# A change to a kernel

A Trainium2 kernel in raw Bass. Each change is traced through the code before it is run; then its result is given, and at the end why.

## The inputs

From the reference program:

~~~python
D_MODEL = 1024
BATCH = 1
SEQ = 256
DEPTH = 2
DEC_BATCH = 8
DEC_SEQ = 1
PAST_LEN = 2048
PAGE_SIZE = 128
N_LAYERS_A = (DEPTH + 1) // 2
N_LAYERS_B = DEPTH // 2
DN_HEADS = 8
DN_DK = 128
DN_DV = 128
DN_QK_W = DN_HEADS * DN_DK
DN_V_W = DN_HEADS * DN_DV
CONV_WIDTH = 4
CONV_CH = 2 * DN_QK_W + DN_V_W
CHUNK = 64
POOL_WINDOWS = (2, 4, 8, 16)
POOL_GROUPS = len(POOL_WINDOWS)
POOL_W = D_MODEL
POOL_GW = POOL_W // POOL_GROUPS
POOL_BUF = max(POOL_WINDOWS) - 1
N_MEM = 256
X_HEADS = 4
X_DH = 128
X_W = X_HEADS * X_DH
D_FF = 2816
N_EXPERTS = 8
TOP_K = 2
D_FF_EXPERT = 3584
A_IN_W = CONV_CH + DN_V_W + 2 * DN_HEADS + X_W
A_MIX_W = DN_V_W + X_W
B_IN_W = POOL_W + X_W
B_MIX_W = POOL_W + X_W
EPS = 1e-6
kernel_name = "hybrid_deltanet_pool_memxattn_decode_step"
_drawn_inputs = setup_inputs
def setup_inputs(seed: int = 0) -> dict:
    key = jax.random.key(seed)
    ks = iter(jax.random.split(key, 40))
    def nrm(shape, scale):
        return jax.random.normal(next(ks), shape, jnp.float32) * scale
    def gain(shape):
        return 1.0 + nrm(shape, 0.1)
    na, nb = N_LAYERS_A, N_LAYERS_B
    return {
        'x_prompt': nrm((BATCH, SEQ, D_MODEL), 1.0),
        'x_sample': nrm((DEC_BATCH, DEC_SEQ, D_MODEL), 1.0),
        'state_dn': nrm((na, DEC_BATCH, DN_HEADS, DN_DK, DN_DV), 0.1),
        'state_dn_conv': nrm((na, DEC_BATCH, CONV_WIDTH - 1, CONV_CH), 1.0),
        'state_pool': nrm((nb, DEC_BATCH, POOL_BUF, POOL_W), 1.0),
        'cache_mem_k': nrm((DEPTH, DEC_BATCH, N_MEM, X_HEADS, X_DH), 1.0),
        'cache_mem_v': nrm((DEPTH, DEC_BATCH, N_MEM, X_HEADS, X_DH), 1.0),
        'mem_prompt': nrm((BATCH, N_MEM, D_MODEL), 1.0),
        'a_norm1': gain((na, D_MODEL)),
        'a_w_in': nrm((na, D_MODEL, A_IN_W), D_MODEL ** -0.5),
        'a_conv_w': nrm((na, CONV_WIDTH, CONV_CH), CONV_WIDTH ** -0.5),
        'a_a_log': jnp.log(jax.random.uniform(next(ks), (na, DN_HEADS), jnp.float32, 1.0, 16.0)),
        'a_dt_bias': -4.0 + nrm((na, DN_HEADS), 0.5),
        'a_o_norm': gain((na, DN_DV)),
        'a_w_out': nrm((na, A_MIX_W, D_MODEL), A_MIX_W ** -0.5),
        'a_norm2': gain((na, D_MODEL)),
        'a_ffn_wi': nrm((na, D_MODEL, 2 * D_FF), D_MODEL ** -0.5),
        'a_ffn_wo': nrm((na, D_FF, D_MODEL), D_FF ** -0.5),
        'b_norm1': gain((nb, D_MODEL)),
        'b_w_in': nrm((nb, D_MODEL, B_IN_W), D_MODEL ** -0.5),
        'b_pool_w': nrm((nb, POOL_GROUPS, POOL_GW, POOL_GW), POOL_GW ** -0.5),
        'b_pool_scale': gain((nb, POOL_W)),
        'b_w_out': nrm((nb, B_MIX_W, D_MODEL), B_MIX_W ** -0.5),
        'b_norm2': gain((nb, D_MODEL)),
        'b_router': nrm((nb, D_MODEL, N_EXPERTS), D_MODEL ** -0.5),
        'b_moe_wi': nrm((nb, N_EXPERTS, D_MODEL, 2 * D_FF_EXPERT), D_MODEL ** -0.5),
        'b_moe_wo': nrm((nb, N_EXPERTS, D_FF_EXPERT, D_MODEL), D_FF_EXPERT ** -0.5),
        'm_norm': gain((DEPTH, D_MODEL)),
        'm_w_k': nrm((DEPTH, D_MODEL, X_W), D_MODEL ** -0.5),
        'm_w_v': nrm((DEPTH, D_MODEL, X_W), D_MODEL ** -0.5),
        'final_norm': gain((D_MODEL,)),
    }
def setup_inputs(seed=0):
    import zlib
    import numpy as np
    out = dict(_drawn_inputs(seed))
    spreads = {}
    factors = {}
    for name, (base, spread) in spreads.items():
        noise = np.random.default_rng([zlib.crc32(name.encode()), seed]).standard_normal(out[name].shape)
        drawn = base * np.exp(spread * noise) if base else spread * noise
        out[name] = __import__('jax').numpy.asarray(drawn.astype(out[name].dtype))
    for name, factor in factors.items():
        out[name] = (out[name] * factor).astype(out[name].dtype)
    return out
~~~

## The kernel

This version passes the check below. Parts that the changes do not touch are left out, as marked.

~~~python
from contextlib import ExitStack
import numpy as np
import concourse.bass as bass
from concourse import mybir
F32 = mybir.dt.float32
F32R = mybir.dt.float32r
I32 = mybir.dt.int32
ALU = mybir.AluOpType
ACT = mybir.ActivationFunctionType
AX = mybir.AxisListType.X
P = 128
D = 1024
KD = D // P
SEQ, NS = 256, 8
T = SEQ + NS
H = 8
NCH = SEQ // P
CW = 4
CT = 24
PRE = CW - 1 + SEQ + CW * NS
ACTW = PRE - (CW - 1)
S0 = SEQ + CW - 1
XH = 4
NM = 256
MT = NM // P
BH = NS * XH
DBH = NS * H
FF = 2816
FT = FF // P
E = 8
FE = 3584
FCN = FE // 512
KE = FE // P
C = P
ROUNDS = -(-T // C)
PW = 15
PCOL = PW + SEQ + (PW + 1) * NS
EPS = 1e-6
DCH = 2048
DRAW = 2
DSET = 2
ARENA = DRAW * DCH + DSET * 2 * DCH
WREG = 28672
PERX = 42
NUP, NDOWN = 28, 14
XCH = 2048
XRAW = 7
XSET = 3
assert PERX % XRAW == 0 and PERX % XSET == 0
TURNED = {4 * f + 10: f for f in range(FE // 512 - 1)} | {32: FE // 512 - 1}
NLVL = 7
KINDS = [("mkv", 8, 2048, True), ("a_in", 18, 2048, True), ("kc0", 4, 2048, False), ("vc0", 4, 2048, False),
# ... lines 53 to 55 left out
DENSE = [(kind, i) for kind, n, _, _ in KINDS for i in range(n)]
ND = len(DENSE)
AT = {c: n for n, c in enumerate(DENSE)}
WIDTH = {kind: w for kind, _, w, _ in KINDS}
SPLIT = {kind: x for kind, _, _, x in KINDS}
HALVED = [n for n, (kind, _) in enumerate(DENSE) if SPLIT[kind]]
TURN = {n: q for q, n in enumerate(HALVED)}
RUN = {n: ("mkv", "a_in").count(k) or 2 * ("a_out", "wi", "wo", "b_in").count(k) or 3 for n, (k, _) in enumerate(DENSE)}
CHUNKS = {"aout": "a_out", "wo": "wo", "bout": "b_out"}
CIDENT, CTRI, CSTRI, CNEG, CLVL = 0, P, 2 * P, 3 * P, 4 * P
CIOTA = CLVL + NLVL * P
CTIE = CIOTA + P
CINV = CTIE + E * E
CN = CINV + 4 * 16
GA1, GA2, GB1, GB2, GFIN, GM0, GM1, GPS = (8 * i for i in range(8))
GON = 64
GTAP = 65
GALOG = GTAP + CT * CW
GDT = GALOG + H
GN = GDT + H
def build(nc, ins, outs):
    ctx = ExitStack()
    with ctx:
        def sb(name, n, dt=F32):
            return ctx.enter_context(nc.sbuf_tensor(name, [P, n], dt))
        def sem(name):
            return ctx.enter_context(nc.semaphore(name))
# ... lines 83 to 87 left out
        epsc = sb("epsc", 1)
        pick = sb("pick", 31)
        small = sb("small", 840)
        nsteps_i = sb("nsteps_i", 1, I32)
# ... lines 92 to 95 left out
        def at(name, off, n, dt):
            return nc.alloc_sbuf_tensor_at(name, [P, n], dt, offset=base + 4 * off)
# ... lines 98 to 106 left out
        PP = [ctx.enter_context(nc.psum_tensor(f"PP{i}", [P, 1024], F32)) for i in range(4)]
        def bank(b):
            return PP[b // 2][:, (b % 2) * 512:(b % 2) * 512 + 512]
# ... lines 110 to 113 left out
        iota = consts[:, CIOTA:CIOTA + P]
        h = hbuf[:, :].rearrange("p (k t) -> p k t", k=KD)
        u = ubuf[:, :].rearrange("p (k t) -> p k t", k=KD)
        def cut(buf, at, n):
            return buf[:, at:at + n]
# ... lines 119 to 125 left out
        memh = [at(f"memh{i}", arena + 4096 * i, 2048, F32R) for i in range(2)]
        meml = [at(f"meml{i}", arena + 4096 * i + 2048, 2048, F32R) for i in range(2)]
# ... lines 128 to 135 left out
        GEN = 1056 + 3168 + 4 * 1024 + 648 + 8100
        gbase = (nc.sbuf_base + 63) // 64 * 64
        sb("activations", GEN + 32)
        def gat_(name, off, n, dt=F32):
            return nc.alloc_sbuf_tensor_at(name, [P, n], dt, offset=gbase + 4 * off)
# ... lines 141 to 151 left out
        SC = 8968
        SCN = GEN - SC
        memT = cut(gen, 1056, KD * NM).rearrange("p (k t) -> p k t", k=KD)
        sq = cut(gen, SC, KD * T)
        rt = cut(gen, SC + 2112, 264)
        rs = cut(gen, SC + 2376, 264)
        memn = [cut(gen, SC + 2640 + 2048 * i, 2048).rearrange("p (k t) -> p k t", k=KD) for i in range(2)]
# ... lines 159 to 170 left out
        DS = SC + 4096
# ... lines 172 to 196 left out
        disp = cut(gen, 13312, 384).rearrange("p (t c) -> p t c", t=3)
# ... lines 198 to 205 left out
        NSTX = (ROUNDS + 1) * E
        posx = cut(ring, tail + 608, NSTX * 3).rearrange("p (s t) -> p s t", t=3)
# ... lines 208 to 228 left out
        def s(name):
            if name not in names:
                names[name] = sem(name)
            return names[name]
        block = ctx.enter_context(nc.Block())
        def read_by(n):
            kind, i = DENSE[n]
            return {"mkv": ("mkv_mm", 2 * (i + 1)), "a_in": ("ain_mm", 2 * (i + 1)),
                    "kc0": ("cache_mm", i + 1), "vc0": ("cache_mm", i + 5),
                    "a_out": ("aout_mm", i + 1), "wi": ("wi_mm", i + 1), "wo": ("wo_mm", i + 1),
                    "b_in": ("bin_mm", 2 * (i + 1)), "pool": ("pm_mm", 8),
                    "kc1": ("cache_mm", i + 9), "vc1": ("cache_mm", i + 13), "b_out": ("bout_mm", i + 1)}[kind]
        def arrived(eng, n):
            eng.wait_ge(slot_loaded[n % DRAW], 16 * (n // DRAW + 1))
            return draw[n % DRAW][:, 0:WIDTH[DENSE[n][0]]]
        def halves(n):
            q, w = TURN[n], WIDTH[DENSE[n][0]]
            return dhi[q % DSET][:, 0:w], dlo[q % DSET][:, 0:w]
        def dense_high(a, n):
            x, q = arrived(a, n), TURN[n]
            if q >= DSET:
                name, count = read_by(HALVED[q - DSET])
                a.wait_ge(s(name), count)
            a.activation(halves(n)[0], x, ACT.Copy).then_inc(s("d_hi"), 1)
        def dense_low(v, n):
            v.wait_ge(s("d_hi"), TURN[n] + 1)
            high, low = halves(n)
            v.tensor_tensor(low, draw[n % DRAW][:, 0:WIDTH[DENSE[n][0]]], high.bitcast(F32), ALU.subtract)\
                .then_inc(s("d_lo"), 1)
        wi_e = ins["wi_e"].rearrange("e (k p) n -> e p k n", p=P)
        wo_e = ins["wo_e"].rearrange("e (k p) n -> e p k n", p=P)
        def expert_source(e, c):
            if c < NUP:
                col = (c // 2 % 2) * FE + (c // 4) * 512
                k = 4 * (c % 2)
                return wi_e[bass.ds(e, 1), :, k:k + 4, col:col + 512].rearrange("e p k n -> p (e k) n")
            k = 2 * (c - NUP)
            return wo_e[bass.ds(e, 1), :, k:k + 2, :].rearrange("e p k n -> p (e k) n")
        def as_chunk(buf, c):
            return buf.rearrange("p (k n) -> p k n", n=512 if c < NUP else D)
        def raw_of(c):
            return cut(raw, (c % XRAW) * XCH, XCH)
        def new_state(v, g):
            v.wait_ge(s("sd_outer"), g + 1)
            for x in range(4):
                sl = state[:, (4 * g + x) * P:(4 * g + x + 1) * P]
                ins_ = v.scalar_tensor_tensor(out=sl, in0=sl, scalar=sgb[:, 4 * g + x:4 * g + x + 1],
                                              in1=bank(2 + g % 2)[:, x * P:(x + 1) * P], op0=ALU.mult, op1=ALU.add)
            ins_.then_inc(s("state_new"), 1)
        @block.sync
        def _(sp):
# ... lines 280 to 299 left out
            def load(e, c, before):
                before()
                sp.dma_start(as_chunk(raw_of(c), c), expert_source(e, c)).then_inc(raw_loaded[c % XRAW], 16)
            def step(e, after, st):
                for c in range(XSET, PERX):
                    load(e, c, lambda: sp.wait_ge(s("w_lo"), st * PERX + (c - XRAW + 1)))
                for c in range(XSET):
                    load(after, c, lambda: sp.wait_ge(s("w_lo"), st * PERX + (PERX + c - XRAW + 1)))
            sp.wait_ge(s("wo_mm"), KD)
            for c in range(PERX + XSET):
                load(c // PERX, c % PERX, lambda: sp.wait_ge(s("w_lo"), c - XRAW + 1) if c >= XRAW else None)
            with sp.Fori(1, E - 1) as e:
                step(e, e + 1, e)
            step(E - 1, 0, E - 1)
            sp.wait_ge(s("steps_known"), 1)
            n_rounds = sp.value_load(nsteps_i[0:1, 0:1], min_val=1, max_val=ROUNDS)
            with sp.If(n_rounds > 1):
# ... lines 317 to 326 left out
        def _(pool):
            pool.memset(ones[:, :], 1.0).then_inc(s("ones_set"), 1)
            pool.memset(epsc[:, :], EPS).then_inc(s("ones_set"), 1)
            pool.memset(pick[:, 0:15], 0.0).then_inc(s("ones_set"), 1)
            pool.memset(pick[:, 16:31], 0.0).then_inc(s("ones_set"), 1)
            pool.memset(pick[:, 15:16], 1.0).then_inc(s("ones_set"), 1)
            def store(dst, src):
                pool.dma_start(dst, src).then_inc(s("outputs_stored"), 16)
            pool.wait_ge(s("mem_kv"), 16)
            for l in range(2):
# ... lines 337 to 360 left out
        def _(a):
            own = [0]
            def link(ins_):
                own[0] += 1
                ins_.then_inc(s("act_own"), 1)
                a.wait_ge(s("act_own"), own[0])
            def norm(i, src, n, ready, scale, eps_in=epsc, sqb=None, rtb=None):
                sqb = sq if sqb is None else sqb
                rtb = rt if rtb is None else rtb
                for k in range(KD):
                    ready(k)
                    a.activation(sqb[:, k * n:(k + 1) * n], src[:, k, :], ACT.Square).then_inc(s("norm_sq"), 1)
                a.wait_ge(s("norm_ss"), i + 1)
                a.activation(rtb[:, 0:n], bank(0)[:, 0:n], ACT.Sqrt, bias=epsc[:, 0:1], scale=scale)\
                    .then_inc(s("norm_rt"), 1)
            a.wait_ge(s("ones_set"), 2)
            a.wait_ge(s("gains_loaded"), 16)
            def high(dst, src, n, tiles, ready):
                for k in tiles:
                    ready(k)
                    a.activation(dst[:, k * n:(k + 1) * n], src[:, k, :], ACT.Copy).then_inc(s("m_hi"), 1)
            def next_high(n):
                q = TURN[n] + DSET
                if q < len(HALVED) and RUN[HALVED[q]] == RUN[n]:
                    dense_high(a, HALVED[q])
            norm(0, memT, NM, lambda k: a.wait_ge(s("mem_loaded"), 16), 1.0 / D)
            dense_high(a, 0)
            high(memh[0], memn[0], NM, range(KD), lambda k: a.wait_ge(s("norm_u"), k + 1))
            dense_high(a, 1)
            high(memh[1], memn[1], NM, range(KD), lambda k: a.wait_ge(s("norm_u"), KD + k + 1))
            for g in range(16):
                l, i = g // 8, g % 8
                a.wait_ge(s("mkv_mm"), g + 1)
                if i < 4:
                    a.activation(mk[l][:, i * NM:(i + 1) * NM], bank(i)[:, 0:NM], ACT.Copy).then_inc(s("mem_kv"), 1)
                else:
                    half, x = (i - 4) // 2, i % 2
                    a.activation(mv[l][:, x * 512 + half * 256:x * 512 + half * 256 + 256], bank(i)[:, 0:256], ACT.Copy)\
                        .then_inc(s("mem_kv"), 1)
                if g == 3:
                    for k in range(KD):
                        a.wait_ge(s("x_loaded"), 16)
                        a.activation(sq[:, k * T:(k + 1) * T], h[:, k, :], ACT.Square).then_inc(s("norm_sq"), 1)
                if g == 5:
                    a.wait_ge(s("norm_rs"), 1)
                    a.wait_ge(s("norm_ss"), 2)
                    a.activation(rt[:, 0:T], bank(0)[:, 0:T], ACT.Sqrt, bias=epsc[:, 0:1], scale=1.0 / D)\
                        .then_inc(s("norm_rt"), 1)
                if g == 9:
                    high(uh[0], u, T, range(KD), lambda k: a.wait_ge(s("norm_u"), 2 * KD + k + 1))
                if i % 2:
                    next_high(g // 2)
            a.wait_ge(s("ba_mm"), 1)
            a.wait_ge(s("gba_zero"), 1)
            a.activation(gba[:, 0:2, :], bank(1)[:, 0:32].rearrange("p (t c) -> p t c", t=2), ACT.Copy).then_inc(s("gba_out"), 1)
            a.activation(gba[0:NS, 2, :], bank(1)[0:NS, 32:48], ACT.Copy).then_inc(s("gba_out"), 1)
            a.wait_ge(s("gba_out"), 2)
            a.activation(gb, gba[:, :, 0:8], ACT.Exp, scale=-1.0).then_inc(s("gate_exp"), 1)
            a.activation(gea, gains[:, GALOG:GALOG + H], ACT.Exp).then_inc(s("gate_exp"), 1)
            a.wait_ge(s("gate_ax"), 1)
            link(a.activation(ge, gax, ACT.Exp, scale=-1.0))
            a.activation(gl, ge, ACT.Ln, bias=ones[:, 0:1]).then_inc(s("gate_exp"), 1)
            a.wait_ge(s("convbuf_loaded"), 16)
            smp = pre[:, :, CW - 1 + SEQ:PRE].rearrange("p m (b j) -> p m b j", j=CW)
# ... lines 425 to 427 left out
            def silu_of(m):
                a.wait_ge(s("conv_done"), m + 1)
                a.activation(act[:, m, :], act[:, m, :], ACT.Silu).then_inc(s("conv_silu"), 1)
            for t in range(36):
# ... lines 432 to 444 left out
                if 0 <= t - 9 < 2 * H:
                    a.wait_ge(s("conv_silu"), t - 8)
                    a.activation(sqq[:, (t - 9) * ACTW:(t - 8) * ACTW], act[:, t - 9, :], ACT.Square).then_inc(s("l2_sq"), 1)
            a.wait_ge(s("l2_mm"), 1)
            a.activation(l2root[0:2 * H, :], bank(4)[0:2 * H, 0:ACTW], ACT.Sqrt, bias=epsc[0:2 * H, 0:1]).then_inc(s("head_rt"), 1)
            a.wait_ge(s("coef_dif"), 1)
            for dst, src in ((ceG, cG), (ctail, cdl), (ceGl, cgt[:, 0:16]), (sgb[:, 0:64], sgt[:, 0:64])):
                a.activation(dst, src, ACT.Exp).then_inc(s("coef_exp"), 1)
            def attention(l, between=lambda: None):
                Pr = Pr_of[l]
                a.wait_ge(s("diag_zero"), 1)
# ... lines 456 to 484 left out
            for c in range(NCH):
                a.wait_ge(s("dl_neg"), c + 1)
                for x in range(H):
                    a.activation(DTb[:, x * P:(x + 1) * P], MLb[:, x * P:(x + 1) * P], ACT.Exp,
                                 bias=cnG[:, c * H + x:c * H + x + 1]).then_inc(s("dl_dt"), 1)
                a.activation(Xb, PP[0][:, :], ACT.Exp).then_inc(s("dl_eg"), 1)
                for lv in range(1, NLVL + 1):
# ... lines 492 to 511 left out
            for x in range(H):
                a.activation(sq[:, x * T:(x + 1) * T], cat[:, x, :], ACT.Square).then_inc(s("on_sq"), 1)
            a.wait_ge(s("on_mm"), 1)
            a.activation(rt[0:H, :], bank(0)[0:H, 0:T], ACT.Sqrt, bias=epsc[0:H, 0:1], scale=1.0 / P).then_inc(s("head_rt"), 1)
# ... lines 516 to 522 left out
            def residual_norm(i, name, last):
                for t in range(KD + 1):
                    if t < KD:
                        for n in last(t):
                            next_high(n)
                    if t:
                        a.wait_ge(s(f"{name}_h"), t)
                        a.activation(sq[:, (t - 1) * T:t * T], h[:, t - 1, :], ACT.Square).then_inc(s("norm_sq"), 1)
                a.wait_ge(s("norm_ss"), i + 1)
                a.activation(rt[:, 0:T], bank(0)[:, 0:T], ACT.Sqrt, bias=epsc[:, 0:1], scale=1.0 / D).then_inc(s("norm_rt"), 1)
# ... lines 533 to 558 left out
            def pooled():
                a.wait_ge(s("pm_mm"), 8)
                for t in range(8):
                    a.activation(cat[:, t, :], bank(t)[:, 0:T], ACT.Copy, scale=gains[:, GPS + t:GPS + t + 1])\
                        .then_inc(s("pm_cat"), 1)
# ... lines 564 to 570 left out
            for t in range(KD - DSET):
                next_high(AT["b_out", t])
            norm(4, h, T, lambda k: a.wait_ge(s("bout_h"), k + 1), 1.0 / D, sqb=fsq, rtb=frt)
            a.wait_ge(s("outputs_stored"), 32)
            def halve(c, st, again=0):
                a.wait_ge(raw_loaded[c % XRAW], st * (16 * PERX // XRAW) + (16 * (PERX // XRAW * again + c // XRAW + 1)))
                q = c + PERX * again - XSET
                if q >= 0:
                    name, n = ("up_mm", NUP) if q < NUP else ("down_mm", NDOWN)
                    a.wait_ge(s(name), st * n + ((q if q < NUP else q - NUP) + 1))
                a.activation(whi[c % XSET][:, :], raw_of(c), ACT.Copy).then_inc(s("w_hi"), 1)
# ... lines 582 to 594 left out
            def slots():
                a.activation(xsh[:, :], PP[1][:, :], ACT.Copy).then_inc(s("xs_hi"), 1)
            a.wait_ge(s("gat_mm"), 1)
            slots()
            a.wait_ge(s("steps_known"), 1)
            n_rounds = a.value_load(nsteps_i[0:1, 0:1], min_val=1, max_val=ROUNDS)
            with a.Fori(0, n_rounds * E) as st:
# ... lines 602 to 624 left out
        def _(v):
            own = [0]
            def link(ins_):
                own[0] += 1
                ins_.then_inc(s("dve_own"), 1)
                v.wait_ge(s("dve_own"), own[0])
            m_lo = [0]
            def low(dst, high_, src, n, k):
                m_lo[0] += 1
                v.wait_ge(s("m_hi"), m_lo[0])
                v.tensor_tensor(dst[:, k * n:(k + 1) * n], src[:, k, :], high_[:, k * n:(k + 1) * n].bitcast(F32), ALU.subtract)\
                    .then_inc(s("m_lo"), 1)
            def next_low(n):
                q = TURN[n] + DSET
                if q < len(HALVED) and RUN[HALVED[q]] == RUN[n]:
                    dense_low(v, HALVED[q])
            def norm(i, src, n, dsts, rtb=None, rsb=None, halves_=None):
                rtb = rt if rtb is None else rtb
                rsb = rs if rsb is None else rsb
                v.wait_ge(s("norm_rt"), i + 1)
                if i:
                    v.wait_ge(s("norm_u"), (i + 1) * KD)
                v.reciprocal(rsb[:, 0:n], rtb[:, 0:n]).then_inc(s("norm_rs"), 1)
                v.wait_ge(s("norm_rs"), i + 1)
                for dst, g in dsts:
                    for k in range(KD + 2):
                        if k < KD:
                            v.scalar_tensor_tensor(out=dst[:, k, :], in0=src[:, k, :], scalar=gains[:, g + k:g + k + 1],
                                                   in1=rsb[:, 0:n], op0=ALU.mult, op1=ALU.mult).then_inc(s("norm_u"), 1)
                        if k >= 2 and halves_:
                            low(halves_[1], halves_[0], dst, n, k - 2)
            v.memset(gba, 0.0).then_inc(s("gba_zero"), 1)
            v.wait_ge(s("gains_loaded"), 16)
            v.wait_ge(s("mem_loaded"), 16)
            norm(0, memT, NM, [(memn[0], GM0)])
            dense_low(v, 0)
            for k in range(KD):
                v.scalar_tensor_tensor(out=memn[1][:, k, :], in0=memT[:, k, :], scalar=gains[:, GM1 + k:GM1 + k + 1],
                                       in1=rs[:, 0:NM], op0=ALU.mult, op1=ALU.mult).then_inc(s("norm_u"), 1)
                low(meml[0], memh[0], memn[0], NM, k)
            dense_low(v, 1)
            for k in range(KD):
                low(meml[1], memh[1], memn[1], NM, k)
            for i in range(8):
                if i == 3:
                    v.wait_ge(s("consts_loaded"), 48)
                    v.wait_ge(s("x_loaded"), 16)
                    norm(1, h, T, [(u, GA1)])
                if i == 5:
                    for k in range(KD):
                        low(ul[0], uh[0], u, T, k)
                next_low(i)
            v.wait_ge(s("gba_out"), 2)
# ... lines 678 to 697 left out
            for c in range(18):
# ... lines 699 to 703 left out
                for j in range(CW):
                    for m in range(2 * g, 2 * g + 2):
# ... lines 706 to 708 left out
                        ins_ = v.tensor_scalar(act[:, m, :], pre[:, m, 0:ACTW], tap, None, ALU.mult) if j == 0 else \
                            v.scalar_tensor_tensor(out=act[:, m, :], in0=pre[:, m, j:j + ACTW], scalar=tap,
                                                   in1=act[:, m, :], op0=ALU.mult, op1=ALU.add)
                        ins_.then_inc(s("conv_tap") if j < CW - 1 else s("conv_done"), 1)
            cio = convio.rearrange("p (m c) -> p m c", m=CT)
            smp = pre[:, :, CW - 1 + SEQ:PRE].rearrange("p m (b j) -> p m b j", j=CW)
            v.tensor_copy(cio[:, :, 0:3], pre[:, :, SEQ:SEQ + 3]).then_inc(s("conv_state"), 1)
            for b in range(NS):
                ins_ = v.tensor_copy(cio[:, :, 3 + 3 * b:6 + 3 * b], smp[:, :, b, 1:CW])
            ins_.then_inc(s("conv_state"), 1)
            v.wait_ge(s("head_rt"), 1)
            v.reciprocal(l2inv[0:2 * H, :], l2root[0:2 * H, :]).then_inc(s("head_inv"), 1)
            def l2_scale():
                for x in range(2 * H):
                    v.wait_ge(s("l2_mm"), x + 2)
                    v.scalar_tensor_tensor(out=act[:, x, :], in0=act[:, x, :], scalar=P ** -0.5 if x < H else 1.0,
                                           in1=bank(4 + x % 4)[:, 0:ACTW], op0=ALU.mult, op1=ALU.mult).then_inc(s("l2_done"), 1)
# ... lines 726 to 735 left out
            v.tensor_tensor(cbeG, ceG, gbp, ALU.mult).then_inc(s("coef_beg"), 1)
            def attention(l, between=lambda: None):
                Pr = Pr_of[l]
                for t in range(2):
# ... lines 740 to 757 left out
            def per_head(c, coef):
                return coef[:, c * H:(c + 1) * H].unsqueeze(2).to_broadcast([P, H, P])
            def heads(b):
                return b.rearrange("p (m c) -> p m c", m=H)
            for c in range(NCH):
# ... lines 763 to 804 left out
                else:
                    v.wait_ge(s("S_done"), 1)
                    v.wait_ge(s("dl_o"), c + 1)
                    link(v.tensor_tensor(heads(Sb), heads(Sb), per_head(c, ceGl), ALU.mult))
                    v.tensor_tensor(Sb, Sb, PP[3][:, :], ALU.add).then_inc(s("S_done"), 1)
            def cols64(m0):
                return act[:, m0:m0 + H, S0:S0 + CW * (NS - 1) + 1:CW].rearrange("p x b -> p b x")
            def as_bx(b):
                return b.rearrange("p (b x) -> p b x", x=H)
# ... lines 814 to 836 left out
            for g in range(16):
# ... lines 838 to 845 left out
                if g == 2:
                    v.wait_ge(s("head_rt"), 2)
                    v.reciprocal(rs[0:H, :], rt[0:H, :]).then_inc(s("head_inv"), 1)
                if g < H:
                    v.wait_ge(s("on_sq"), g + 1)
# ... lines 851 to 855 left out
                    v.wait_ge(s("on_mm"), x + 2)
                    v.tensor_tensor(cat[:, x, :], cat[:, x, :], bank(4 + x % 4)[:, 0:T], ALU.mult).then_inc(s("on_done"), 1)
            new_state(v, 15)
            dense_low(v, AT["a_out", 0])
            v.wait_ge(s("S_stored"), 16)
            for k in range(H, H + XH):
                low(catl[0], cath[0], cat, T, k)
            for k in range(H):
                low(catl[0], cath[0], cat, T, k)
            dense_low(v, AT["a_out", 1])
            def residual(name, chunks):
                for t in range(KD):
                    v.wait_ge(s(f"{name}_mm"), chunks * (t + 1))
                    v.tensor_tensor(h[:, t, :], h[:, t, :], bank(t)[:, 0:T], ALU.add).then_inc(s(f"{name}_h"), 1)
                    for i in range(chunks):
                        next_low(AT[CHUNKS[name], chunks * t + i])
            residual("aout", 1)
            norm(2, h, T, [(u, GA2)], halves_=(uh[1], ul[1]))
            for f in range(FT):
                v.wait_ge(s("wi_sil"), f + 1)
                if f >= 2:
                    v.wait_ge(s("hid_hi"), f - 1)
                    v.wait_ge(s("hid_lo"), f - 1)
                v.tensor_tensor(hidf[f % 2], sil[f % 2], bank(2 * (f % 4) + 1)[:, 0:T], ALU.mult).then_inc(s("wi_prod"), 1)
                next_low(AT["wi", f])
                v.wait_ge(s("hid_hi"), f + 1)
                sl = slice(f * T, (f + 1) * T)
                v.tensor_tensor(hidl[:, sl], hidf[f % 2], hidh[:, sl].bitcast(F32), ALU.subtract).then_inc(s("hid_lo"), 1)
# ... lines 884 to 890 left out
            for b in range(NS):
                ins_ = v.tensor_copy(psv[:, :, b, 0:PW], pbv[:, :, b, :])
            ins_.then_inc(s("pin_zero"), 1)
            for i in range(6):
                next_low(AT["b_in", i])
# ... lines 896 to 898 left out
            def pooling():
# ... lines 900 to 902 left out
                for b in range(NS):
                    ins_ = v.tensor_copy(pstv[:, :, PW + PW * b:PW + PW * (b + 1)], psv[:, :, b, 1:PW + 1])
                ins_.then_inc(s("pool_state"), 1)
                src = pin
                for g in range(4):
# ... lines 908 to 927 left out
                    ins_ = v.tensor_tensor(pd[:, m0:m0 + 2, 0:16], fx, u[:, m0:m0 + 2, 0:16], ALU.subtract)
                    ins_.then_inc(s("pool_d"), 1)
                    v.wait_ge(s("pool_d"), g + 1)
            attention(1, pooling)
# ... lines 932 to 937 left out
            def halve(c, want):
                v.wait_ge(s("w_hi"), want)
                v.tensor_tensor(wlo[c % XSET][:, :], raw_of(c), whi[c % XSET][:, :].bitcast(F32), ALU.subtract)\
                    .then_inc(s("w_lo"), 1)
# ... lines 942 to 955 left out
            link(v.tensor_tensor(o1, o1, o2, ALU.add))
            link(v.reduce_sum(rank.rearrange("p (t e) -> p t e", t=3), o1, AX))
            v.tensor_tensor(rr[1].rearrange("p (t e) -> p t e", t=3), lg, mx[:, 0:3].unsqueeze(2).to_broadcast([P, 3, E]),
                            ALU.subtract)
            v.tensor_scalar(sel, rank, 1.5, None, ALU.is_lt).then_inc(s("rt_sub"), 1)
            v.wait_ge(s("rt_sub"), 1)
            v.wait_ge(s("rt_exp"), 1)
            link(v.tensor_tensor(gat, rr[1], sel, ALU.mult))
            link(v.reduce_sum(mx[:, 0:3], gat.rearrange("p (t e) -> p t e", t=3), AX))
            link(v.reciprocal(mx[:, 0:3], mx[:, 0:3]))
            link(v.tensor_tensor(gat.rearrange("p (t e) -> p t e", t=3), gat.rearrange("p (t e) -> p t e", t=3),
                                 mx[:, 0:3].unsqueeze(2).to_broadcast([P, 3, E]), ALU.mult))
            v.wait_ge(s("pos_mm"), 1)
            link(v.tensor_copy(pos, bank(0)[:, 0:24]))
            link(v.tensor_copy(cnt8[:, 0:8], bank(0)[:, 24:32]))
            link(v.tensor_scalar(rr[6], sel, 1e4, -1e4, ALU.mult, ALU.add))
            link(v.tensor_tensor(pos, pos, rr[6], ALU.add))
            for r in range(ROUNDS + 1):
                v.tensor_scalar(posx[:, r * E:(r + 1) * E, :].rearrange("p e t -> p t e"),
                                pos.rearrange("p (t e) -> p t e", t=3), -float(r * C), None, ALU.add)
                link(v.tensor_copy(gatex[:, r * E:(r + 1) * E, :].rearrange("p e t -> p t e"),
                                   gat.rearrange("p (t e) -> p t e", t=3)))
            link(v.reduce_max(cnt8[:, 8:9], cnt8[:, 0:8], AX))
            link(v.memset(cnt8[:, 9:10], 1.0))
            for r in range(1, ROUNDS):
                link(v.scalar_tensor_tensor(out=cnt8[:, 9:10], in0=cnt8[:, 8:9], scalar=float(r * C), in1=cnt8[:, 9:10],
                                            op0=ALU.is_gt, op1=ALU.add))
            v.tensor_copy(nsteps_i[:, :], cnt8[:, 9:10]).then_inc(s("steps_known"), 1)
            def dispatch(dst, at):
                for t in range(3):
                    n = P if t < 2 else NS
                    v.tensor_scalar(dst[0:n, t, :], iota[0:n, :], posx[0:n, at, t:t + 1] if isinstance(at, int) else
                                    posx[0:n, bass.ds(at, 1), t:t + 1].rearrange("p a b -> p (a b)"), None, ALU.is_equal)\
                        .then_inc(s("disp"), 1)
            def slots(want):
                v.wait_ge(s("xs_hi"), want)
                v.tensor_tensor(xsl[:, :], PP[1][:, :], xsh[:, :].bitcast(F32), ALU.subtract).then_inc(s("xs_lo"), 1)
            v.wait_ge(s("steps_known"), 1)
            dispatch(disp, 0)
            v.memset(comb, 0.0).then_inc(s("comb_out"), 1)
            v.memset(yslot, 0.0).then_inc(s("y_out"), 1)
            slots(1)
            n_rounds = v.value_load(nsteps_i[0:1, 0:1], min_val=1, max_val=ROUNDS)
            def add_back(before):
                for t in range(KD):
                    v.wait_ge(s("cmb_mm"), before + (t + 1))
                    v.tensor_tensor(h[:, t, :], h[:, t, :], bank(2 + t % 4)[:, 0:T], ALU.add).then_inc(s("comb_h"), 1)
            with v.Fori(0, n_rounds * E) as st:
                v.wait_ge(s("disp"), st * 3 + 3)
                for t in range(3):
                    n = P if t < 2 else NS
                    v.tensor_scalar(dispg[0:n, t, :], disp[0:n, t, :],
                                    gatex[0:n, bass.ds(st, 1), t:t + 1].rearrange("p a b -> p (a b)"), None, ALU.mult)\
                        .then_inc(s("dispg"), 1)
                v.wait_ge(s("gat_mm"), st + 1)
# ... lines 1011 to 1040 left out
        def _(t_):
            pe = t_
            def norm(i, n, sqb=None):
                sqb = sq if sqb is None else sqb
                pe.wait_ge(s("ones_set"), 1)
                for k in range(KD):
                    pe.wait_ge(s("norm_sq"), KD * i + k + 1)
                    mm = pe.matmul(bank(0)[:, 0:n], ones[:, :], sqb[:, k * n:(k + 1) * n], start=(k == 0), stop=(k == KD - 1))
                mm.then_inc(s("norm_ss"), 1)
            def split_product(out, lhs, rhs, first, last):
                for i, (l, r) in enumerate(((0, 0), (0, 1), (1, 0))):
                    mm = pe.matmul(out, lhs[l], rhs[r], start=first and i == 0, stop=last and i == 2)
                return mm
            def weights(n, nk):
                pe.wait_ge(s("d_lo"), TURN[n] + 1)
                return [x.rearrange("p (k c) -> p k c", k=nk) for x in halves(n)]
            def tile(out, w, col, moving, n, ks, first=True, last=True, ready=None):
                for i, (kw, km) in enumerate(ks):
                    if ready is not None:
                        pe.wait_ge(s("m_lo"), ready(i))
                    mm = split_product(out, [x[:, kw, col:col + P] for x in w],
                                       [x[:, km * n:(km + 1) * n] for x in moving],
                                       first and i == 0, last and i == len(ks) - 1)
                return mm
            norm(0, NM)
            pe.wait_ge(s("norm_rt"), 1)
            square = [(k, k) for k in range(KD)]
            for g in range(16):
                l, i = g // 8, g % 8
                w = weights(g // 2, KD)
                if g == 5:
                    pe.wait_ge(s("mem_kv"), 1)
                    norm(1, T)
                if g == 8:
                    pe.wait_ge(s("norm_rt"), 2)
                if g >= 8:
                    pe.wait_ge(s("mem_kv"), g - 7)
                if i == 0:
                    pe.wait_ge(s("m_lo"), KD * (l + 1))
                if i < 4:
                    mm = tile(bank(i)[:, 0:NM], w, (i % 2) * P, (memh[l], meml[l]), NM, square)
                else:
                    x = i % 2
                    for k in range(KD):
                        mm = split_product(bank(i)[:, 0:256], [y[:, k * NM + x * P:k * NM + (x + 1) * P] for y in (memh[l], meml[l])],
                                           [y[:, k, :] for y in w], k == 0, k == KD - 1)
                mm.then_inc(s("mkv_mm"), 1)
            pe.wait_ge(s("mem_kv"), 16)
            pe.wait_ge(s("consts_loaded"), 48)
            pe.wait_ge(s("norm_u"), 3 * KD)
            wb = wba[:, :].rearrange("p (k c) -> p k c", k=KD)
            for t in range(3):
                n = P if t < 2 else NS
# ... lines 1094 to 1097 left out
            pe.wait_ge(s("gba_out"), 2)
            pe.wait_ge(s("m_lo"), 3 * KD)
            for t in range(36):
                w = weights(AT["a_in", t // 2], KD)
                if t >= 8:
                    pe.wait_ge(s("ain_out"), t - 7)
                tile(bank(t % 8)[:, 0:T], w, (t % 2) * P, (uh[0], ul[0]), T, square).then_inc(s("ain_mm"), 1)
            pe.wait_ge(s("ain_out"), 36)
            pe.wait_ge(s("l2_sq"), 2 * H)
# ... lines 1107 to 1117 left out
            def row_to_all(out, rows, x, n):
                return pe.matmul(out, ident[0:n, x:x + 1].to_broadcast([n, P]), rows[0:n, :], start=True, stop=True)
            def l2_rows():
                pe.wait_ge(s("head_inv"), 1)
                pe.wait_ge(s("coef_dif"), 1)
                for x in range(2 * H):
                    if x >= 4:
                        pe.wait_ge(s("l2_done"), x - 3)
                    row_to_all(bank(4 + x % 4)[:, 0:ACTW], l2inv, x, 2 * H).then_inc(s("l2_mm"), 1)
                pe.wait_ge(s("l2_done"), 2 * H)
            def attention(l, between=lambda: None):
                Pr = Pr_of[l]
                for t in range(2):
# ... lines 1131 to 1172 left out
            for c in range(NCH):
# ... lines 1174 to 1228 left out
                R = vtok
                if c:
# ... lines 1231 to 1235 left out
                    R = Xb
# ... lines 1237 to 1332 left out
            def pooled():
                pe.wait_ge(s("att_exp"), 9 + 2 * XH)
                w = arrived(pe, AT["pool", 0]).rearrange("p (g k c) -> p g k c", g=4, k=2)
                for t in range(8):
                    pe.wait_ge(s("pool_d"), t // 2 + 1)
                    for k in range(2):
                        mm = pe.matmul(bank(t)[:, 0:T], w[:, t // 2, k, (t % 2) * P:(t % 2 + 1) * P],
                                       pd[:, (t // 2) * 2 + k, :], start=(k == 0), stop=(k == 1))
                    mm.then_inc(s("pm_mm"), 1)
                pe.wait_ge(s("pm_cat"), 8)
# ... lines 1343 to 1378 left out
            def gather():
                for k in range(KD):
                    for t in range(3):
                        n = P if t < 2 else NS
                        mm = pe.matmul(PP[1][:, k * C:(k + 1) * C], xtok[0:n, t, k * P:(k + 1) * P], disp[0:n, t, :],
                                       start=(t == 0), stop=(t == 2))
                mm.then_inc(s("gat_mm"), 1)
# ... lines 1386 to 1390 left out
            def combine(before, tiles):
                for t in tiles:
                    if t >= 4:
                        pe.wait_ge(s("comb_h"), before + (t - 3))
                    pe.matmul(bank(2 + t % 4)[:, 0:T], yslot[:, t * P:(t + 1) * P], comb, start=True, stop=True)\
                        .then_inc(s("cmb_mm"), 1)
            with pe.Fori(0, n_rounds * E) as st:
                def up(c):
                    f, g = c // 4, c // 2 % 2
                    pe.wait_ge(s("w_lo"), st * PERX + (c + 1))
                    w = [as_chunk(x[c % XSET][:, :], c) for x in (whi, wlo)]
                    for k in range(4):
                        kk = (c % 2) * 4 + k
                        mm = split_product(bank(2 * (f % 2) + g), [x[:, kk * C:(kk + 1) * C] for x in (xsh, xsl)],
                                           [x[:, k, :] for x in w], kk == 0, kk == KD - 1)
                    mm.then_inc(s("up_mm"), 1)
                def turn(f):
                    pe.wait_ge(s("up_h"), st * FCN + (f + 1))
                    if f >= 2:
                        pe.wait_ge(s("ht_lo"), st * FCN + (f - 1))
                    for x in range(4):
                        mm = pe.transpose(bank(4 + f % 2)[:, x * C:(x + 1) * C], hslot[f % 2][:, x * P:(x + 1) * P], ident)
                    mm.then_inc(s("ht_mm"), 1)
# ... lines 1414 to 1457 left out
def kernel(**inputs):
# ... lines 1459 to 1461 left out
    def fm(x):
        t, d = x.shape
        return x.T.reshape(d // P, P, t).transpose(1, 0, 2).reshape(P, -1)
    def tiles(w, per):
        k, n = w.shape
        return w.reshape(k // P, P, n // per, per).transpose(2, 1, 0, 3).reshape(n // per, P, -1)
    def col(g):
        return g.reshape(-1, P).T
    def rows(g):
        return np.broadcast_to(g.reshape(1, -1), (P, g.size))
# ... lines 1472 to 1478 left out
    J, I = i[:, None], i[None, :]
# ... lines 1480 to 1519 left out
    for name, a in arrays.items():
        a = np.ascontiguousarray(a)
        sent[f"in_{name}"] = a
        ins[name] = nc.dram_tensor(f"in_{name}", a.shape, F32, kind="ExternalInput").ap()
    outs = {n: nc.dram_tensor(f"out_{n}", sh, F32, kind="ExternalOutput").ap() for n, sh in shapes.items()}
# ... lines 1525 to 1528 left out
    S = o["S"].reshape(P, H, P).transpose(1, 0, 2)[None, None]
# ... lines 1530 to 1538 left out
~~~

## The check

Each version is built for the chip and then run in the instruction-level simulator with its race detector on. The run must end, and the outputs must be finite and agree with the reference within bounds. A version can fail by a data race, a semaphore race, a deadlock, NaN or inf, wrong values, a read of memory that it has not written, or a refusal by the build. The simulator fills memory that was never written with NaN and refuses most reads of bytes that still belong to an earlier tile.

## Change 1, to the kernel above

~~~diff
--- before.py
+++ after.py
@@ -383,8 +383,14 @@
                 q = TURN[n] + DSET
                 if q < len(HALVED) and RUN[HALVED[q]] == RUN[n]:
                     dense_high(a, HALVED[q])
-            norm(0, memT, NM, lambda k: a.wait_ge(s("mem_loaded"), 16), 1.0 / D)
+            def root(i, n):
+                a.wait_ge(s("norm_ss"), i + 1)
+                a.activation(rt[:, 0:n], bank(0)[:, 0:n], ACT.Sqrt, bias=epsc[:, 0:1], scale=1.0 / D).then_inc(s("norm_rt"), 1)
+            for k in range(KD):
+                a.wait_ge(s("mem_loaded"), 16)
+                a.activation(sq[:, k * NM:(k + 1) * NM], memT[:, k, :], ACT.Square).then_inc(s("norm_sq"), 1)
             dense_high(a, 0)
+            root(0, NM)
             high(memh[0], memn[0], NM, range(KD), lambda k: a.wait_ge(s("norm_u"), k + 1))
             dense_high(a, 1)
             high(memh[1], memn[1], NM, range(KD), lambda k: a.wait_ge(s("norm_u"), KD + k + 1))
@@ -403,9 +409,7 @@
                         a.activation(sq[:, k * T:(k + 1) * T], h[:, k, :], ACT.Square).then_inc(s("norm_sq"), 1)
                 if g == 5:
                     a.wait_ge(s("norm_rs"), 1)
-                    a.wait_ge(s("norm_ss"), 2)
-                    a.activation(rt[:, 0:T], bank(0)[:, 0:T], ACT.Sqrt, bias=epsc[:, 0:1], scale=1.0 / D)\
-                        .then_inc(s("norm_rt"), 1)
+                    root(1, T)
                 if g == 9:
                     high(uh[0], u, T, range(KD), lambda k: a.wait_ge(s("norm_u"), 2 * KD + k + 1))
                 if i % 2:
@@ -656,13 +660,14 @@
             v.memset(gba, 0.0).then_inc(s("gba_zero"), 1)
             v.wait_ge(s("gains_loaded"), 16)
             v.wait_ge(s("mem_loaded"), 16)
+            dense_low(v, 0)
             norm(0, memT, NM, [(memn[0], GM0)])
-            dense_low(v, 0)
+            for k in range(KD):
+                low(meml[0], memh[0], memn[0], NM, k)
+            dense_low(v, 1)
             for k in range(KD):
                 v.scalar_tensor_tensor(out=memn[1][:, k, :], in0=memT[:, k, :], scalar=gains[:, GM1 + k:GM1 + k + 1],
                                        in1=rs[:, 0:NM], op0=ALU.mult, op1=ALU.mult).then_inc(s("norm_u"), 1)
-                low(meml[0], memh[0], memn[0], NM, k)
-            dense_low(v, 1)
             for k in range(KD):
                 low(meml[1], memh[1], memn[1], NM, k)
             for i in range(8):
@@ -865,10 +870,11 @@
             dense_low(v, AT["a_out", 1])
             def residual(name, chunks):
                 for t in range(KD):
+                    for n in range(chunks * t, chunks * (t + 1) - 1):
+                        next_low(AT[CHUNKS[name], n])
                     v.wait_ge(s(f"{name}_mm"), chunks * (t + 1))
                     v.tensor_tensor(h[:, t, :], h[:, t, :], bank(t)[:, 0:T], ALU.add).then_inc(s(f"{name}_h"), 1)
-                    for i in range(chunks):
-                        next_low(AT[CHUNKS[name], chunks * t + i])
+                    next_low(AT[CHUNKS[name], chunks * (t + 1) - 1])
             residual("aout", 1)
             norm(2, h, T, [(u, GA2)], halves_=(uh[1], ul[1]))
             for f in range(FT):
@@ -965,14 +971,23 @@
             link(v.reciprocal(mx[:, 0:3], mx[:, 0:3]))
             link(v.tensor_tensor(gat.rearrange("p (t e) -> p t e", t=3), gat.rearrange("p (t e) -> p t e", t=3),
                                  mx[:, 0:3].unsqueeze(2).to_broadcast([P, 3, E]), ALU.mult))
+            def dispatch(dst, at):
+                for t in range(3):
+                    n = P if t < 2 else NS
+                    v.tensor_scalar(dst[0:n, t, :], iota[0:n, :], posx[0:n, at, t:t + 1] if isinstance(at, int) else
+                                    posx[0:n, bass.ds(at, 1), t:t + 1].rearrange("p a b -> p (a b)"), None, ALU.is_equal)\
+                        .then_inc(s("disp"), 1)
             v.wait_ge(s("pos_mm"), 1)
             link(v.tensor_copy(pos, bank(0)[:, 0:24]))
             link(v.tensor_copy(cnt8[:, 0:8], bank(0)[:, 24:32]))
             link(v.tensor_scalar(rr[6], sel, 1e4, -1e4, ALU.mult, ALU.add))
             link(v.tensor_tensor(pos, pos, rr[6], ALU.add))
             for r in range(ROUNDS + 1):
-                v.tensor_scalar(posx[:, r * E:(r + 1) * E, :].rearrange("p e t -> p t e"),
-                                pos.rearrange("p (t e) -> p t e", t=3), -float(r * C), None, ALU.add)
+                ins_ = v.tensor_scalar(posx[:, r * E:(r + 1) * E, :].rearrange("p e t -> p t e"),
+                                       pos.rearrange("p (t e) -> p t e", t=3), -float(r * C), None, ALU.add)
+                if r == 0:
+                    link(ins_)
+                    dispatch(disp, 0)
                 link(v.tensor_copy(gatex[:, r * E:(r + 1) * E, :].rearrange("p e t -> p t e"),
                                    gat.rearrange("p (t e) -> p t e", t=3)))
             link(v.reduce_max(cnt8[:, 8:9], cnt8[:, 0:8], AX))
@@ -981,20 +996,13 @@
                 link(v.scalar_tensor_tensor(out=cnt8[:, 9:10], in0=cnt8[:, 8:9], scalar=float(r * C), in1=cnt8[:, 9:10],
                                             op0=ALU.is_gt, op1=ALU.add))
             v.tensor_copy(nsteps_i[:, :], cnt8[:, 9:10]).then_inc(s("steps_known"), 1)
-            def dispatch(dst, at):
-                for t in range(3):
-                    n = P if t < 2 else NS
-                    v.tensor_scalar(dst[0:n, t, :], iota[0:n, :], posx[0:n, at, t:t + 1] if isinstance(at, int) else
-                                    posx[0:n, bass.ds(at, 1), t:t + 1].rearrange("p a b -> p (a b)"), None, ALU.is_equal)\
-                        .then_inc(s("disp"), 1)
             def slots(want):
                 v.wait_ge(s("xs_hi"), want)
                 v.tensor_tensor(xsl[:, :], PP[1][:, :], xsh[:, :].bitcast(F32), ALU.subtract).then_inc(s("xs_lo"), 1)
-            v.wait_ge(s("steps_known"), 1)
-            dispatch(disp, 0)
             v.memset(comb, 0.0).then_inc(s("comb_out"), 1)
             v.memset(yslot, 0.0).then_inc(s("y_out"), 1)
             slots(1)
+            v.wait_ge(s("steps_known"), 1)
             n_rounds = v.value_load(nsteps_i[0:1, 0:1], min_val=1, max_val=ROUNDS)
             def add_back(before):
                 for t in range(KD):
@@ -1075,10 +1083,11 @@
                     pe.wait_ge(s("norm_rt"), 2)
                 if g >= 8:
                     pe.wait_ge(s("mem_kv"), g - 7)
-                if i == 0:
-                    pe.wait_ge(s("m_lo"), KD * (l + 1))
+                if g == 8:
+                    pe.wait_ge(s("m_lo"), 2 * KD)
                 if i < 4:
-                    mm = tile(bank(i)[:, 0:NM], w, (i % 2) * P, (memh[l], meml[l]), NM, square)
+                    mm = tile(bank(i)[:, 0:NM], w, (i % 2) * P, (memh[l], meml[l]), NM, square,
+                              ready=(lambda k: k + 1) if g == 0 else None)
                 else:
                     x = i % 2
                     for k in range(KD):
~~~

### Trace

1. The hunks, in order.
   - ACT start: `norm(0, ...)` is opened up into squares to `sq`, `dense_high(a, 0)`, then `root(0, NM)` (bank 0, `rt`, `norm_rt`).
   - ACT g == 5: `root(1, T)` replaces the written-out wait and Sqrt.
   - DVE start: `dense_low(v, 0)` goes before `norm(0)`. The `meml[0]` lows and `dense_low(v, 1)` go before the `memn[1]` products.
   - DVE `residual`: all `next_low` calls of a tile but the last go before the `{name}_mm` wait.
   - DVE router: `dispatch` is defined earlier. `posx` round 0 gets a `link`, and `dispatch(disp, 0)` follows it.
   - DVE before its loop: the `steps_known` wait moves below the `comb` and `yslot` memsets and `slots(1)`.
   - PE g == 0: the single `m_lo` wait becomes one wait per k. At g == 8 the wait is `m_lo` >= 16.

2. ACT and DVE start: is there a cycle? ACT waits for `mem_loaded`, issues 8 squares (`norm_sq` 1..8), then `dense_high(a, 0)`. That has q = 0 < DSET, so it waits only for `slot_loaded[0]` >= 16. DVE's `dense_low(v, 0)` waits for `d_hi` >= 1, which needs nothing from DVE. PE's `norm(0, NM)` needs `ones_set` and `norm_sq` 8 and gives `norm_ss` 1. `root(0, NM)` then gives `norm_rt` 1. DVE makes `norm_rs` 1 and `norm_u` 1..8. ACT's `high(memh[0])` waits for `norm_u` k+1, giving `m_hi` 1..8. DVE's first eight `low` calls wait for exactly those. ACT then does `dense_high(a, 1)`, giving `d_hi` 2, for which `dense_low(v, 1)` waits. DVE makes `norm_u` 9..16, ACT's second `high` gives `m_hi` 9..16, and the last lows follow. Each wait is met by earlier work, so there is no cycle here.

3. Are the DVE operands visible? `low(meml[0], memh[0], memn[0], NM, k)` reads `memn[0]`, which DVE wrote itself. The Trainium skill's page "VectorE: DVE Perf Modes" says that a same-engine read after write needs a semaphore. `m_hi` k+1 was raised by an ACT instruction issued after ACT waited for `norm_u` k+1, so the chain covers it. The `memn[1]` products read `rs` after `v.wait_ge(s("norm_rs"), i + 1)`. `low(meml[1])` k waits for `m_hi` 9+k, after `norm_u` 9+k. The chunk-0 low reads `draw[0]` and `dhi[0]`. `d_hi` 1 follows the load wait on ACT.

4. Do later counts still hold? DVE's `norm(1)` waits for `norm_u` >= 16, which is the last `memn[1]` product. That also guards `rs` before `reciprocal` overwrites it. `m_lo` runs 1..8 for `meml[0]` and 9..16 for `meml[1]`, as before. Placement: `sq` takes SC..SC+2048 of its 2112 words, `rt` starts at SC+2112, `rs` at SC+2376, and `memn` runs from SC+2640 to SC+6736, so nothing overlaps.

5. PE g == 0: does any matmul read a tile that is not ready? `tile(..., square, ready=...)` runs i = 0..7 and waits for `m_lo` 1..8 before each split product. That product reads columns km*NM onward with km = i. `m_lo` i+1 implies `m_hi` i+1, so both halves are complete. After i = 7 the count is 8, which serves g = 1..7. At g = 8 the wait is 2*KD = 16, equal to the old KD*(1+1). Weights need `d_lo` 1 for g = 0, 1 and `d_lo` 2 for g = 2, 3. Both come from DVE before its chunk loop.

6. Bank 0: can the g = 0 product meet ACT's Sqrt? PE has `pe.wait_ge(s("norm_rt"), 1)` after `norm(0, NM)`, so the read is over. At g == 5 `root(1, T)` has the same `norm_ss` 2 wait, bias, scale and increment as the lines removed, and the `norm_rs` >= 1 wait that protects `rt` stays. `sq` is rewritten at g == 3, after `mkv_mm` 4, when PE's first sum is long finished.

7. Chunk 2 onward: `next_high(0)` runs at ACT g == 1 and needs `mkv_mm` >= 2 through `read_by`. PE reaches that with chunk 0 alone and `m_lo` 8. DVE's `next_low(0)` waits for `d_hi` 3. ACT must first finish `high(memh[1])`, whose `norm_u` values come before `next_low(0)` in DVE's program. This closes.

8. `residual` with one chunk: `range(t, t)` is empty, and the final call `next_low(AT[.., t])` is the old one. `a_out` is unchanged.

9. `residual` for `wo`: the call and the `KINDS` row are left out. A 2816 x 128 column tile is 2816 words per partition, over the 2048 slot, so two chunks per tile are likely. Trip t = 0: `next_low(wo 0)` makes the low half of wo 2 and waits for its `d_hi`. ACT's `dense_high` for wo 2 waits for `wo_mm` >= 1, which PE gives using wo 0. The lows of wo 0 and wo 1 came from `next_low(AT["wi", f])` at f = 20, 21. DVE next waits for `wo_mm` 2, adds tile 0, and makes the low of wo 3.

10. Could ACT be waiting for `wo_h` while DVE waits for a high? `residual_norm` runs `next_high` over `last(t)` before `a.wait_ge(s(f"{name}_h"), t)`. The lambda itself is unseen. `wo_h` t comes from DVE trip t-1, which now first needs the high behind chunk 2(t-1). That high is issued at ACT trip t-1, or even trip t, and both are before the wait for `wo_h` t. Middle trip t = 3: DVE needs the high of wo 8, which waits for `wo_mm` 7. PE does wo 6 with the low from trip 2. Last trip t = 7: the low of b_in 0 needs `wo_mm` 15, and PE's wo 15 needs the low made at t = 6. The order of lows is unchanged, so `d_lo` counts keep their meaning. A low overwrites `dlo` only after `d_hi`, itself issued after the `read_by` count. No deadlock shows.

11. Early dispatch: is `posx` ready? At r == 0 `link(ins_)` raises `dve_own` and waits for it before `dispatch(disp, 0)` reads `posx[0:n, 0, t:t + 1]`. `own[0]` is a Python counter, so one more link shifts later waits with it. `iota` is constant data. Three `disp` increments stay the first three, so `st * 3 + 3` still matches. For r = 1..3 `ins_` has no increment, but the linked `gatex` copy follows it on a FIFO engine, and the kept `steps_known` wait comes before the loop.

12. Does `disp` overwrite something live? It occupies gen words 13312..13696. `posx` is in `ring`. The places of `pos`, `gat`, `cnt8`, `gatex` and `xtok` are left out, so their distance from `disp` cannot be shown. The selection matmul had finished, since `pos_mm` was awaited above.

13. Gather can now begin while DVE still counts rounds. PE writes PP[1] (banks 2, 3). DVE's router reads of bank 0 are linked before the dispatch, and the round counting touches only SBUF. ACT writes `xsh` after `gat_mm` 1. Whether `xsh` shares bytes with router scratch depends on left-out lines. Nothing printed makes them meet.

14. The later `steps_known` wait: DVE increments it before the memsets, so ACT and PE are not held by DVE's `slots(1)`. `slots(1)` needs `xs_hi` 1, from ACT after `gat_mm` 1, and ACT does that before its own `steps_known` wait. `v.value_load` still follows the wait, so `nsteps_i` is complete. The memsets read nothing. `dispatch` is defined before both of its uses and keeps the same operands.

15. Weighing: every reordering keeps its semaphore chain and every count its order. The riskiest new access is the early `dispatch(disp, 0)`, closed for its input by `link(ins_)` and for its counts by the unchanged three `disp` increments. What remains is unseen placement of `disp` and `xsh` against router scratch, and the unseen `last` lambda. The forecast is that the version passes.

Verdict before the run: it passes the check (chance of passing: 90 in 100).

### Result

The version passed the check.

## Why change 1 passed

A near version failed with a data race:

~~~text
RaceCondition: Single-core race (core 0)
READ(nsteps_i) without proper synchronization with prior op WRITE(nsteps_i) which is DVE instruction #682, but this READ is only synchronized with DVE instructions through #681.
Prior Instruction I-4099 : DVE TensorCopy wait:S[dve_own]>=67 out=[dt.int32@nsteps_i_set:[[1, 128], [1, 1]]] in=[dt.float32@ring_49_set+27433:[[28672, 128], [1, 1]]]  update:S[steps_known]++1
Current Instruction I-4105 : DVE TensorLoad out=[R[DVE_tmp_load_nsteps_i_4104]] in=[dt.int32@nsteps_i_set:[[1, 1], [1, 1]]] 
~~~

From that version to this one:

~~~diff
--- before.py
+++ after.py
@@ -1003,4 +1003,5 @@
             v.memset(yslot, 0.0).then_inc(s("y_out"), 1)
             slots(1)
+            v.wait_ge(s("steps_known"), 1)
             n_rounds = v.value_load(nsteps_i[0:1, 0:1], min_val=1, max_val=ROUNDS)
             def add_back(before):
~~~

The place most easily broken is the DVE's own read of `nsteps_i`. The old `v.wait_ge(s("steps_known"), 1)` stood before `dispatch(disp, 0)`. The change moves dispatch ahead of the round counting and drops that wait there, so `v.value_load(nsteps_i[0:1, 0:1], ...)` needs its own. The wait re-added after `slots(1)` supplies it.

The near version lacks only that line. Its message names the pair: the write is the DVE TensorCopy I-4099 (DVE #682, `steps_known`++), the read is the TensorLoad I-4105, synchronized only through #681. `slots(1)` does not help. Its `xs_hi` wait likely reaches back through `gat_mm` to `disp`, which is now raised before that copy. Program order did not count for the checker (rule from the message). The Trainium skill's PSUM page says the sequencer waits for earlier instructions to be dispatched, not completed; applying this to the load is an inference.

The other moves hold too. `link(ins_)` orders the round 0 `posx` write before dispatch reads it. `ready=(lambda k: k + 1)` makes product k of g == 0 wait for its own half, and `m_lo` 16 still precedes g == 8. The early `next_low` of a tile needs highs that ACT issues before it waits for that tile's `_h`, as far as the printed lines show.

On a chip. No chip run of this version is shown, and a pass in the simulator leaves that open.

The trace in hindsight. The forecast was right. Step 14 decided it: `v.value_load` still follows the moved wait, so `nsteps_i` is complete, which is exactly the line the near version lacked. Step 15 ranked the early `dispatch(disp, 0)` as riskier, and step 11 closed it with `link(ins_)`. Steps 9 and 10 rested on the unseen `KINDS` row and `last` lambda, steps 12 and 13 on unseen placement of router scratch. The pass settles these for the simulator: no deadlock in the residual order, and no race involving `disp` or `xsh`.

To carry over. When a wait is moved past work that no longer needs it, list every later reader it also covered, register loads such as `value_load` included, and check that each still has a wait on the write's own increment or on that of a later compute instruction of the same engine, or on an increment that another engine raised after such a wait (as `m_hi` after `norm_u` in step 3), or an explicit drain, since any other chain through another engine may start before that write.
